# A change to a kernel

A Trainium2 kernel in Tile. Each change is traced through the code before it is run; then its result is given, and at the end why.

## The inputs

From the reference program:

~~~python
D_MODEL = 1024
BATCH = 1
SEQ = 256
DEPTH = 2
CHUNK = 64
DN_HEADS = 8
DN_DK = 128
DN_DV = 128
DN_WIDTH = DN_HEADS * DN_DK
CONV_K = 4
SA_HEADS = 8
SA_HD = 128
SA_WIDTH = SA_HEADS * SA_HD
IDX_HEADS = 8
IDX_HD = 64
TOPK_MAX = 256
Q_BLOCK = 128
XA_HEADS = 4
XA_HD = 256
XA_WIDTH = XA_HEADS * XA_HD
N_MEM = 256
ROPE_THETA = 500000.0
ROPE_DIV = 4
D_FF = ((8 * D_MODEL // 3 + 255) // 256) * 256
N_BRANCH = 3
NORM_EPS = 1e-6
IN_SIZES = (DN_WIDTH, DN_WIDTH, DN_HEADS * DN_DV, DN_HEADS * DN_DV, DN_HEADS, DN_HEADS,
            SA_WIDTH, SA_WIDTH, SA_WIDTH, IDX_HEADS * IDX_HD, IDX_HD, IDX_HEADS,
            XA_WIDTH, N_BRANCH * D_MODEL)
N_IN = sum(IN_SIZES)
GRID_W = 64
CTX_LEN = 256
N_EVEN = (DEPTH + 1) // 2
N_ODD = DEPTH // 2
N_MOD = 6
EPS = 1e-6
ROPE_BASE = 10000.0
POOL_WINDOWS = (2, 4, 8, 16)
POOL_GROUP = D_MODEL // 16
POOL_WIDTH = POOL_GROUP * len(POOL_WINDOWS)
DIFF_HEAD_DIM = 64
DIFF_V_DIM = 2 * DIFF_HEAD_DIM
MLA_HEADS = D_MODEL // 128
def setup_inputs(seed=0):
    out = dict(first_inputs(seed))
    for name, value in second_inputs(seed + 1).items():
        if name != "x":
            out[name + "_2"] = value
    return out
def setup_inputs(seed=0):
    import zlib
    import numpy as np
    out = dict(_drawn_inputs(seed))
    spreads = {}
    factors = {'norm_mem': 5.749,
     'dn_norm': 3.416,
     'mod_b_2': 2.856,
     'pool_scale_2': 2.674,
     'q_norm_g_2': 5.73,
     'kv_norm_g_2': 4.273}
    for name, (base, spread) in spreads.items():
        noise = np.random.default_rng([zlib.crc32(name.encode()), seed]).standard_normal(out[name].shape)
        drawn = base * np.exp(spread * noise) if base else spread * noise
        out[name] = __import__('jax').numpy.asarray(drawn.astype(out[name].dtype))
    for name, factor in factors.items():
        out[name] = (out[name] * factor).astype(out[name].dtype)
    return out
~~~

## The kernel

This version passes the check below. Parts that the changes do not touch are left out, as marked.

~~~python
import math
from contextlib import ExitStack, contextmanager
import numpy as np
import concourse.bass as bass
import concourse.tile as tile
from concourse import mybir
F32 = mybir.dt.float32
F32R = mybir.dt.float32r
I32 = mybir.dt.int32
AF = mybir.ActivationFunctionType
OP = mybir.AluOpType
AX = mybir.AxisListType
PSUM = bass.MemoryType.PSUM
P = 128
# ... lines 15 to 19 left out
FF = 2816
# ... lines 21 to 28 left out
CST_SECOND = ["trif", "slot", "axcos", "axsin", "invcnt", "half"]
def _constants():
    i = np.arange(P)
    f = np.float32
    same = (i[:, None] // 64) == (i[None, :] // 64)
# ... lines 34 to 40 left out
    for s in (1, 2, 4, 8, 16, 32):
        pair = (i[:, None] // (2 * s)) == (i[None, :] // (2 * s))
        c[f"lev{s}"] = (pair & ((i[None, :] // s) % 2 == 1) & ((i[:, None] // s) % 2 == 0)).astype(f)
# ... lines 44 to 52 left out
    c["slot"] = np.tile(i.astype(f)[None], (P, 1))
# ... lines 54 to 59 left out
    ct = np.concatenate([cos[0], cos[0], cos[1], cos[1]], axis=1)
    st = np.concatenate([-sin[0], sin[0], -sin[1], sin[1]], axis=1)
# ... lines 62 to 64 left out
    for g, w in enumerate((2, 4, 8, 16)):
        n = np.clip(t + w // 2, 0, S) - np.clip(t - w // 2, 0, S)
        cnt[(g % 2) * 64:(g % 2) * 64 + 64, g // 2] = (1.0 / n).astype(f)
    c["invcnt"] = cnt.reshape(P, 2 * S)
    half = np.zeros((P, 2), f)
    half[:64, 0] = 1.0
    half[64:, 1] = 1.0
    c["half"] = half
    off, table, parts = 0, {}, []
    for k in CST_ALL + CST_FIRST + CST_SECOND:
        table[k] = (off, c[k].shape[1])
        parts.append(c[k])
        off += c[k].shape[1]
    return table, np.ascontiguousarray(np.concatenate(parts, axis=1).astype(f))
CST_AT, CST = _constants()
class Acts:
    def __init__(self, n=256):
# ... lines 82 to 87 stand in the diff
        s = slice(j * 256, (j + 1) * 256)
        for k in self.hi_at:
            X.hi_at[k], X.lo_at[k] = self.hi_at[k][:, s], self.lo_at[k][:, s]
        return X
    def hi(self, k):
        return self.hi_at[k]
    def lo(self, k):
        return self.lo_at[k]
    def put(self, i, hi, lo):
        for b in range(2):
            s = slice(b * 256, (b + 1) * 256)
            self.hi_at[2 * i + b], self.lo_at[2 * i + b] = hi[:, s], lo[:, s]
def halves(ap):
# ... lines 101 to 107 left out
def spread(col, n, m):
    return col[:, :, None].to_broadcast([P, n, m])
class Kernel:
# ... lines 111 to 122 left out
    BUFS = {"x": 4, "c": 4, "h": 8, "u": 16, "o": 12, "d": 22, "w": 5, "e": 4}
    PS_BUFS = {"mm": 4, "pa": 3, "md": 1}
    def __init__(self, ctx, tc, I, out, dbg=None):
        self.ctx, self.tc, self.nc, self.I, self.out, self.dbg = ctx, tc, tc.nc, I, out, dbg
# ... lines 127 to 129 left out
        self.wp = e(tc.tile_pool(name="wts", bufs=1))
        self.up = e(tc.tile_pool(name="uni", bufs=1))
# ... lines 132 to 139 left out
    def nm(self, s):
        self.n += 1
        return f"{s}_{self.n}"
    def U(self, tag, dt=F32):
        return self.up.tile([P, 512], dt, name=self.nm(tag), tag=tag, bufs=self.BUFS[tag])
    def tmp(self, tag, shape, dt=F32, bufs=2):
        return self.sp.tile(shape, dt, name=self.nm(tag), tag=tag, bufs=bufs)
    def one(self, name, shape, dt=F32):
        return self.fp.tile(shape, dt, name=name, tag=name)
    def ps(self, tag):
        return self.pp.tile([P, 512], F32, name=self.nm(tag), tag=tag, bufs=self.PS_BUFS[tag])
    def mm(self, out, lhsT, rhs, start, stop):
        self.nc.tensor.matmul(out, lhsT, rhs, start=start, stop=stop, skip_group_check=True)
    def tr(self, out, in_, start=True, stop=True):
        n = in_.shape[0]
        self.nc.tensor.matmul(out, in_, self.c["ident"][:n, :n], start=start, stop=stop,
                              is_transpose=True, skip_group_check=True)
    def tt(self, out, a, b, op):
        self.nc.vector.tensor_tensor(out, a, b, op=op)
    def ts(self, out, a, s1, s2=None, op0=OP.mult, op1=None):
        if op1 is None:
            self.nc.vector.tensor_scalar(out, a, s1, None, op0=op0)
        else:
            self.nc.vector.tensor_scalar(out, a, s1, s2, op0=op0, op1=op1)
    def stt(self, out, a, s, b, op0, op1, accum=None):
        self.nc.vector.scalar_tensor_tensor(out, a, s, b, op0=op0, op1=op1, accum_out=accum)
    def act(self, out, in_, func, bias=0.0, scale=1.0, accum=None):
        kw = {}
        if accum is not None:
            kw["accum_out"] = accum
        self.nc.scalar.activation(out, in_, func, bias=bias, scale=scale, **kw)
    def fill(self, n):
        drip, self.drip = self.drip, 0
        for _ in range(n):
# ... lines 174 to 177 left out
    def later(self, n):
        at = self.tc.cur_priority
        self.tc.cur_priority = at + n
        yield
        self.tc.cur_priority = at
    @contextmanager
    def along(self, steps, rate):
        kept = self.todo, self.drip, self.owed, self.cap
        self.todo, self.drip, self.owed, self.cap = steps, rate, 0, 99
        yield
        self.todo, self.drip, self.owed, self.cap = kept
        for _ in steps:
# ... lines 190 to 198 left out
    def split(self, hi, lo, src):
        self.nc.scalar.copy(hi, src)
        self.tt(lo, src, hi.bitcast(F32), OP.subtract)
    def pairs(self, units, tag, low=None):
        X = Acts()
        for i, x in enumerate(units):
# ... lines 205 to 208 left out
    def rsqrt(self, v, n):
        i = self.tmp("rs_i", [P, 16], I32)[:, :n]
        self.nc.vector.tensor_scalar(i, v.bitcast(I32), 1, None, op0=OP.logical_shift_right)
        yi = self.tmp("rs_y", [P, 16], I32)[:, :n]
        self.ts(yi, i, -1.0, float(0x5F3759DF), OP.mult, OP.add)
        y = yi.bitcast(F32)
        for _ in range(3):
# ... lines 216 to 224 left out
    def load_consts(self, pool, key, names):
        o = CST_AT[names[0]][0]
        n = sum(CST_AT[k][1] for k in names)
        t = pool.tile([P, n], F32, name=f"cst_{key}", tag=f"cst_{key}")
# ... lines 229 to 232 left out
    def load_vectors(self, pool, key, vecs):
        at, r = {}, 0
        rows = []
        for names, ap in vecs:
            names = [names] if isinstance(names, str) else names
            n = ap.shape[0]
            for i, name in enumerate(names):
                at[name] = r + i * n // len(names)
            rows.append((r, n, ap))
            r += n
        cols = pool.tile([P, r], F32, name=f"vec_{key}", tag=f"vec_{key}")
        for g in range(0, r, P):
            ge = min(r, g + P)
            rt = self.U("e")[:, 0:P]
            for (o, n, ap) in rows:
# ... lines 248 to 250 left out
            pt = self.ps("pa")
            self.tr(pt[:, :ge - g], rt[:ge - g, :])
            self.nc.vector.tensor_copy(cols[:, g:ge], pt[:, :ge - g])
        return lambda name, k=0, n=1: cols[:, at[name] + k:at[name] + k + n]
    def granules(self, w, KC, segs):
        nc = self.nc
        segs = [(w,) + sg if len(sg) == 2 else sg for sg in segs]
        cw = sum(sg[2] for sg in segs)
        step, sub = max(1, self.GRAN // cw), max(1, self.SUB // cw)
        for k0 in range(0, KC, step):
            nk = min(step, KC - k0)
            raw = self.wp.tile([P, nk, cw], F32, name=self.nm("raw"), tag="raw", bufs=self.W_BUFS[0])
            o = 0
            for (ws, c0, n) in segs:
                nc.sync.dma_start(raw[:, :, o:o + n],
                                  ws[k0 * P:(k0 + nk) * P, c0:c0 + n].rearrange("(k p) n -> p k n", p=P))
                o += n
            for s0 in range(0, nk, sub):
                ns = min(sub, nk - s0)
                part = raw[:, s0:s0 + ns]
                h = self.wp.tile([P, ns, cw], F32R, name=self.nm("wh"), tag="wh", bufs=self.W_BUFS[1])
                l = self.wp.tile([P, ns, cw], F32R, name=self.nm("wl"), tag="wl", bufs=self.W_BUFS[2])
                with self.tc.high_priority(self.AHEAD):
                    nc.scalar.copy(h, part)
                    self.tt(l, part, h.bitcast(F32), OP.subtract)
                yield k0 + s0, ns, h, l
# ... lines 277 to 280 left out
    def lin_fm(self, w, KC, X, segs, evict):
        N = X.n
        nf = sum(sg[-1] for sg in segs) // P
        pb = 512 // N
        nb = nf // pb
        tags = ["mm"] * nb
        if N == 512:
            self.flip = not self.flip
            if self.flip:
                tags = ["pa", "pa", "pa", "md"][:nb]
        ps = [self.ps(t) for t in tags]
        for k0, nk, h, l in self.granules(w, KC, segs):
            for kk in range(nk):
                k = k0 + kk
                xh, xl = X.hi(k), X.lo(k)
                for f in range(nf):
                    b, q = divmod(f, pb)
                    o = ps[b][:, q * N:(q + 1) * N]
                    fs = slice(f * P, f * P + P)
                    self.mm(o, h[:, kk, fs], xh, k == 0 and q == 0, False)
                    self.mm(o, l[:, kk, fs], xh, False, False)
                    self.mm(o, h[:, kk, fs], xl, False, k == KC - 1 and q == pb - 1)
        for b in range(nb):
            evict(b, ps[b])
# ... lines 305 to 311 stand in the diff
            for kk in range(nk):
# ... lines 313 to 321 stand in the diff
            if k0 + nk < KC:
                yield True
        for i, t in enumerate(toks):
            evict(t, ps[i])
        yield True
    def inv_rms(self, units, width):
        ps = self.ps("pa")
        acc = self.U("w")
        self.act(acc, units[0], AF.Square)
        for x in units[1:]:
            sq = self.U("w")
            self.act(sq, x, AF.Square)
            self.tt(acc, acc, sq, OP.add)
# ... lines 335 to 343 left out
        rb = self.ps("pa")
# ... lines 345 to 350 left out
    def norm_plain(self, units, gain):
        rb = self.inv_rms_rows(units, D)
        for i, x in enumerate(units):
            for b, h in enumerate(halves(x)):
                self.stt(h, h, gain(2 * i + b), rb[:, 0:256], OP.mult, OP.mult)
    def norm(self, units, gain, tag):
        rb = self.inv_rms_rows(units, D)
        X = Acts()
        for i, x in enumerate(units):
            hf = self.U("w")
            for b, (d, h) in enumerate(zip(halves(hf), halves(x))):
# ... lines 362 to 366 left out
    def norm_late(self, units, gain, tag):
        X = Acts()
        for i, x in enumerate(units):
            hi, lo = self.U(tag, F32R), self.U(tag, F32R)
            for b in range(2):
                h = halves(hi)[b]
                self.act(h, halves(x)[b], AF.Copy, scale=gain(2 * i + b))
                self.stt(halves(lo)[b], halves(x)[b], gain(2 * i + b), h.bitcast(F32), OP.mult, OP.subtract)
            X.put(i, hi, lo)
        rb = self.inv_rms_rows(units, D)
        X.inv = self.tmp("inv", [P, 256], bufs=1)
# ... lines 378 to 386 left out
    def to_fm(self, raws, tag):
        units = [self.U(tag) for _ in range(4)]
        for t in range(2):
            for hf in range(2):
                pt = self.ps("pa")
                for b in range(4):
                    self.tr(pt[:, b * P:(b + 1) * P], raws[t, hf][:, b * P:(b + 1) * P], b == 0, b == 3)
                for i in range(2):
                    dst = units[hf * 2 + i].rearrange("p (b t) -> p b t", b=2)[:, :, t * P:(t + 1) * P]
                    src = heads(pt[:, i * 256:(i + 1) * 256], 2)
                    if i:
                        self.nc.scalar.copy(dst, src)
                    else:
                        self.nc.vector.tensor_copy(dst, src)
# ... lines 401 to 403 left out
    def residual(self, w, KC, X, x):
        for c in range(2):
            def ev(b, ps, c=c):
                self.tt(x[c * 2 + b], x[c * 2 + b], ps, OP.add)
            self.lin_fm(w, KC, X, [(c * 512, 512)], ev)
    def swiglu_in(self, gate, up, X, tag, c0=0, c1=FF // 256, alone=0):
        A = Acts(X.n)
        nu = X.n // 256
        def finish(c, b, g, u, out):
            th, t2 = self.U("e"), self.U("e")
            if X.inv is not None:
                inv = X.inv[:, None, :].to_broadcast([P, 2, 256])
# ... lines 416 to 418 left out
            self.act(th, g, AF.Tanh, scale=0.5)
            self.stt(th, th, 1.0, g, OP.add, OP.mult)
            if X.inv is not None:
                self.tt(heads(th, 2), heads(th, 2), inv, OP.mult)
            self.tt(t2, th, u, OP.mult)
            hi, lo = out
            self.act(hi, t2, AF.Copy, scale=0.5)
            self.stt(lo, t2, 0.5, hi.bitcast(F32), OP.mult, OP.subtract)
        segs_of = lambda c: [(gate[0], gate[1] + c * 256, 256), (up[0], up[1] + c * 256, 256)]
        pairs = {}
        if nu == 2:
            for c in range(c0, c1):
                pairs[c] = [[self.U(tag, F32R) for _ in range(2)] for _ in range(2)]
                for b in range(2):
                    k = (c - c0) * 2 + b
                    A.hi_at[k], A.lo_at[k] = pairs[c][b]
        for j in (1, 0):
            for c in range(c0, c0 + alone):
                got = []
                def ev(b, ps, got=got, j=j, c=c):
                    got.append(ps)
# ... lines 440 to 443 left out
                self.lin_fm(None, KD, X.part(j), segs_of(c), ev)
        for c in range(c0 + alone, c1):
            segs = segs_of(c)
            got = []
            def ev(b, ps, c=c):
                got.append(ps)
                if b < nu:
                    return
                if nu == 1:
                    out = self.U(tag, F32R), self.U(tag, F32R)
                    A.put(c - c0, *out)
# ... lines 455 to 457 left out
            self.lin_fm(None, KD, X, segs, ev)
        return A
    def finish_half(self, g, u, q, out):
        e = self.U("e")
        th, t2 = halves(e)
        g, u = halves(g)[q], halves(u)[q]
        hi, lo = out
        self.act(th, g, AF.Tanh, scale=0.5)
        self.stt(th, th, 1.0, g, OP.add, OP.mult)
        self.tt(t2, th, u, OP.mult)
        self.act(hi, t2, AF.Copy, scale=0.5)
        self.stt(lo, t2, 0.5, hi.bitcast(F32), OP.mult, OP.subtract)
    def first_block(self):
        nc, I = self.nc, self.I
# ... lines 472 to 482 left out
            self.fp = es.enter_context(self.tc.tile_pool(name="first", bufs=1))
# ... lines 484 to 496 left out
    def layer(self, l, x, X, mem):
        I = self.I
        W = I["w_in"][l]
# ... lines 500 to 517 left out
        U = self.dsa_proj(l, X, W)
        oxa, odn = self.pairs(oxa, "d"), self.pairs(odn, "d", "o")
        at = self.tc.cur_priority
# ... lines 521 to 529 left out
        X = self.norm_late(x, lambda k: self.vec(f"ffn{l}", k), "h")
        A = self.swiglu_in((I["w_ffn_in"][l], 0), (I["w_ffn_in"][l], FF), X, "d")
# ... lines 532 to 539 left out
        X = self.norm(x, lambda k: self.vec(f"mix{l + 1}", k), "h") if l + 1 < DEPTH else None
        return X, mem
    def rope_tables(self):
        nc = self.nc
        pi = self.fp.tile([P, 2], I32, name="pos_i", tag="pos_i")
        src = self.I["positions"][0]
# ... lines 546 to 548 left out
        room = self.U("w")
        at = [0]
        def col():
# ... lines 552 to 594 left out
    def dn_setup(self, l, X, W):
        nc, I = self.nc, self.I
        ba = self.tmp("ba", [P, 2, 16])
        self.sq = {}
        def ev(t, ps):
# ... lines 600 to 609 left out
        room = self.U("w")
# ... lines 611 to 629 left out
        ps = self.ps("pa")
# ... lines 631 to 646 left out
    def dn_gate(self, l, hg, X, W):
        def ev(t, ps):
            th = self.U("e")
# ... lines 650 to 654 left out
    def dn_project(self, l, hg, X, W, steps):
        nc = self.nc
        self.kvq = {}
        for which in (1, 2, 0):
            units = []
            def ev(b, ps, which=which, units=units):
# ... lines 661 to 668 left out
                th = self.U("e")
# ... lines 670 to 676 left out
        ps = self.ps("pa")
        n = 0
        for a, name in enumerate("kq"):
            for b, x in enumerate(self.kvq[name]):
                sq = self.U("w")
                self.act(sq, x, AF.Square)
                for q in range(2):
                    for t in range(2):
                        col = a * 8 + t * 4 + b * 2 + q
# ... lines 686 to 692 left out
    def dn_solve(self, l, hg):
# ... lines 694 to 700 left out
        for t in range(2):
            g = {"rq": rkq[:, 8 + t * 4:12 + t * 4]}
            def src(x, h):
                return blk(x, h)[:, t * P:(t + 1) * P]
            pt = self.ps("pa")
# ... lines 706 to 709 left out
            pt = self.ps("pa")
# ... lines 711 to 714 left out
            pt = self.ps("pa")
# ... lines 716 to 719 left out
            gb = self.ps("pa")
# ... lines 721 to 737 left out
            gb2 = self.ps("pa")
# ... lines 739 to 745 left out
            pa = self.ps("pa")
# ... lines 747 to 750 left out
            pg = self.ps("pa")
# ... lines 752 to 759 left out
            pt = self.ps("pa")
# ... lines 761 to 770 left out
                px = self.ps("pa")
# ... lines 772 to 775 left out
                pu = self.ps("pa")
# ... lines 777 to 779 left out
                    pt = self.ps("pa")
# ... lines 781 to 787 left out
    def dn_scan(self, l, hg, grp, odn):
# ... lines 789 to 794 left out
        for t in range(2):
# ... lines 796 to 805 left out
            pw = self.ps("pa")
# ... lines 807 to 810 left out
            pv = self.ps("pa")
            for h in range(4):
                self.mm(pv[:, S4[h]], g["U"][:, S4[h]], g["vb"][:, S4[h]], h == 0, False)
            po = self.ps("pa")
# ... lines 815 to 826 left out
                    psn = self.ps("pa")
# ... lines 828 to 834 left out
            junk = d()
# ... lines 836 to 848 left out
            pt = self.ps("pa")
# ... lines 850 to 857 left out
    def rope(self, x1, x2, cos, sin, shape):
        n = math.prod(shape[1:])
        room = self.U("w")
# ... lines 861 to 871 left out
        U = {}
# ... lines 873 to 902 left out
            pt = self.ps("pa")
# ... lines 904 to 907 left out
            pt = self.ps("pa")
# ... lines 909 to 918 left out
                ps = self.ps("pa")
# ... lines 920 to 944 left out
    def dsa_attn(self, l, U, sel):
        nc = self.nc
        osa = []
        scale = 128 ** -0.5
        parts = ((0, slice(0, 128)), (1, slice(128, 384)))
# ... lines 950 to 958 left out
                    pt = self.ps("pa")
# ... lines 960 to 967 left out
                po = self.ps("pa")
# ... lines 969 to 971 left out
                    ps = self.ps("pa")
# ... lines 973 to 987 left out
                    pt = self.ps("pa")
# ... lines 989 to 1004 left out
    def mem_kv(self, l, Xm, mk, mv):
        nc = self.nc
        Wm = self.I["w_mem_kv"][l]
        for cc in range(2):
            def ev(b, ps):
# ... lines 1010 to 1014 left out
        for cc in range(2):
            def ev(t, ps, cc=cc):
# ... lines 1017 to 1020 left out
    def mem_attn(self, l, X, W, kv):
# ... lines 1022 to 1024 left out
        for cc in range(2):
            def ev(b, ps):
# ... lines 1027 to 1031 left out
        scale = 256 ** -0.5
        for h in range(4):
# ... lines 1034 to 1056 left out
            for dh in range(2):
                col = h * 256 + dh * P
# ... lines 1059 to 1066 left out
    def merge(self, l, X, W, n, br, o):
        I = self.I
# ... lines 1069 to 1074 left out
        gates = {}
        for cc in range(2):
            def ev(b, ps, cc=cc):
# ... lines 1078 to 1082 left out
        for cc in range(2):
            def ev(b, ps, cc=cc):
# ... lines 1085 to 1099 left out
    def modulation(self):
        nc, I = self.nc, self.I
        self.mods = []
        c2 = self.cond("c", 0, 16)
        th = self.tmp("cth", [P, 16], bufs=1)
        self.act(th, c2, AF.Tanh, scale=0.5)
# ... lines 1106 to 1108 left out
        for g in range(2):
            hi = cT[:, :, 2 * g:2 * g + 1]
            src = th[:, g * 8:g * 8 + 8].rearrange("p (k o) -> p k o", o=1)
            nc.scalar.copy(hi, src)
            self.tt(cT[:, :, 2 * g + 1:2 * g + 2], src, hi.bitcast(F32), OP.subtract)
        for i in range(DEPTH):
# ... lines 1115 to 1117 left out
            for ch in range(12):
# ... lines 1119 to 1126 left out
                row = self.U("e")
# ... lines 1128 to 1131 left out
                pair = ps[:, 0:16].rearrange("p (b o s) -> p b o s", b=4, o=2)
# ... lines 1133 to 1143 left out
    def norm_mod(self, i, which, units, j, tag, whole=False, r=None):
# ... lines 1145 to 1149 left out
        X, out = Acts(), []
# ... lines 1151 to 1168 left out
    def gated_residual(self, i, which, w, KC, X, units, j):
        self.need(i, which * 6 + 5)
        mod = self.mods[i][0]
        gate = lambda k, j: mod[:, which * 24 + 16 + k, j:j + 1]
        for c in range(2):
            def ev(b, ps, c=c):
# ... lines 1175 to 1180 left out
        X = Acts(512)
# ... lines 1182 to 1207 left out
    def second_block(self, x):
        nc, I = self.nc, self.I
        lat = x
        with ExitStack() as es:
            self.fp = es.enter_context(self.tc.tile_pool(name="second", bufs=1))
# ... lines 1213 to 1242 left out
            parts = ((0, 4), (4, 7), (7, 11))
            rows = lambda a, b: (wd[a * 256:b * 256], (b - a) * 2)
            A = [None] * 3
# ... lines 1246 to 1264 left out
                pt = self.ps("pa")
# ... lines 1266 to 1274 left out
        nc, I = self.nc, self.I
# ... lines 1276 to 1294 left out
    def even_proj(self, j, X, M, tag):
        nc = self.nc
        W = self.I["even_w_in_2"][0]
        qk = {}
        for cc in (4, 5, 0, 2, 1, 3):
            def ev(t, ps, cc=cc):
# ... lines 1301 to 1313 left out
                pt = self.ps("pa")
# ... lines 1315 to 1326 left out
    def pool_branch(self, W, X, M, tag):
        nc = self.nc
        def ev(_, ps):
            L = 272
            hi, lo = self.U(tag, F32R), self.U(tag, F32R)
            pp = self.ps("pa")
            for b in range(2):
# ... lines 1334 to 1342 left out
                pair = (s2, s4)
                if b == 1:
                    s8 = step(s4, 4, 268, 2, 2)
                    s16 = step(s8, 8, 264, 4, 4)
                    pair = (s8, s16)
# ... lines 1348 to 1361 left out
    def even_attn(self, j, M, tag):
        nc = self.nc
        scale = 64 ** -0.5
        streams = (1,) if j else (0, 1)
        k0, nk = (256, 256) if j else (0, 512)
        ns = nk // P
        vt = [(st, t) for st in streams for t in range(2)]
        for hp in range(3):
            po = self.ps("pa")
# ... lines 1371 to 1378 left out
                        ps = self.ps("mm")
# ... lines 1380 to 1392 left out
                    pt = self.ps("pa")
# ... lines 1394 to 1403 left out
            junk = self.U("w")
# ... lines 1405 to 1414 left out
            pt = self.ps("pa")
# ... lines 1416 to 1422 left out
    def odd_layer(self, lat, X):
        nc, I, c = self.nc, self.I, self.c
        W = I["odd_w_in_2"][0]
        def scaled(ps, n, tag):
            ss = self.tmp("ess", [P, 4])[:, 0:1]
            junk = self.U("w")
# ... lines 1429 to 1435 left out
        def ev(t, ps):
# ... lines 1437 to 1458 left out
            pt = self.ps("pa")
# ... lines 1460 to 1471 left out
            pt = self.ps("pa")
# ... lines 1473 to 1481 left out
            pt = self.ps("pa")
# ... lines 1483 to 1488 left out
        for cc in range(4):
            qt = {}
            def ev(t, ps):
# ... lines 1492 to 1496 left out
            pt, pr = self.ps("pa"), self.ps("pa")
# ... lines 1498 to 1510 left out
        for hp in range(4):
            pk = [self.ps("mm") for _ in range(2)]
            pv = [self.ps("mm") for _ in range(2)]
            for k0, nk, h, l in self.granules(I["w_ukv_2"][0], 2, [(hp * 512, 512)]):
                for kk in range(nk):
                    k = k0 + kk
                    for a in range(2):
                        fs = slice(a * 256, a * 256 + P)
                        self.mm(pk[a], h[:, kk, fs], KV.hi(k), k == 0, False)
                        self.mm(pk[a], l[:, kk, fs], KV.hi(k), False, False)
                        self.mm(pk[a], h[:, kk, fs], KV.lo(k), False, k == 1)
                    hv, lv = (heads(x[:, kk], 2)[:, :, P:] for x in (h, l))
                    for t in range(4):
                        o = heads(halves(pv[t // 2])[t % 2], 2)
                        s = slice(t * P, (t + 1) * P)
# ... lines 1526 to 1528 left out
            kT.append([self.U("d") for _ in range(2)])
            vv.append([self.U("d") for _ in range(2)])
            for a in range(2):
                nc.scalar.copy(kT[hp][a], pk[a])
                nc.vector.tensor_copy(vv[hp][a], pv[a])
        self.moe_setup()
        scale = 192 ** -0.5
        O = Acts()
        for hp in range(4):
            po = self.ps("md")
            for a in range(2):
                for t in range(2):
                    s = slice(a * 256 + t * P, a * 256 + (t + 1) * P)
                    ps = self.ps("mm")
# ... lines 1543 to 1545 left out
                    nc.vector.tensor_reduce(out=mx, in_=ps, op=OP.max, axis=AX.X)
                    self.ts(mx, mx, -scale)
                    sm = self.tmp("esm", [P, 2], bufs=6)[:, 0:1]
                    p = self.U("u")
                    self.act(p, ps, AF.Exp, bias=mx, scale=scale, accum=sm)
                    nc.vector.reciprocal(sm, sm)
                    self.ts(p, p, sm)
                    pt = self.ps("pa")
                    for n in range(4):
                        self.tr(pt[:, n * P:(n + 1) * P], p[:, n * P:(n + 1) * P], n == 0, n == 3)
                    pT = self.U("w")
                    nc.scalar.copy(pT, pt)
# ... lines 1558 to 1566 left out
        self.dump("lato", [((i,), t) for i, t in enumerate(lat)])
        self.moe(lat)
    def moe_setup(self):
        nc, I, c = self.nc, self.I, self.c
        one = self.one
        rw = one("rw", [P, 8, 8])
# ... lines 1573 to 1575 left out
        shift = mod[:, 24:32, 0:1].to_broadcast([P, 8, 8])
        rws = one("rws", [P, 8, 8])
        self.tt(rws, rw, shift, OP.mult)
        rsum = one("rsum", [P, 8])
        nc.vector.tensor_reduce(out=rsum, in_=rws.rearrange("p k e -> p e k"), op=OP.add, axis=AX.X)
        rwg = one("rwg", [P, 8, 8])
        self.tt(rwg, rw, gains[1][:, :, 0:1].to_broadcast([P, 8, 8]), OP.mult)
        bias = one("rbias", [P, 8])
        ps = self.ps("pa")
        self.mm(ps[:, 0:8], c["ones"], rsum, True, True)
        nc.vector.tensor_copy(bias, ps[:, 0:8])
        shr = [self.U("u") for _ in range(2)]
        for hf in range(2):
# ... lines 1589 to 1591 left out
            ps = self.ps("pa")
            self.mm(ps, c["ones"], dg, True, True)
            nc.scalar.copy(shr[hf], ps)
        self.router = rwg, bias, shr
    def moe(self, lat):
        nc, I, c = self.nc, self.I, self.c
        one = self.one
        rwg, bias, shr = self.router
        gains = self.mods[1][1]
        with self.tc.high_priority(self.ROUTE):
            r = self.inv_rms(lat, D)
            ps = self.ps("pa")
# ... lines 1604 to 1606 left out
            nc.scalar.copy(raw, ps[0:8, 0:256])
            ps = self.ps("pa")
            for t in range(2):
                self.tr(ps[:, t * 8:t * 8 + 8], raw[:, t * P:(t + 1) * P], t == 0, t == 1)
            rows = {}
            for hf in range(2):
                ys = [self.U("u") for _ in range(2)]
                for i, y in enumerate(ys):
                    for b in range(2):
                        k = hf * 4 + i * 2 + b
                        self.act(halves(y)[b], blk(lat, k), AF.Copy, scale=gains[1][:, k, 0:1])
                for t in range(2):
                    pt = rows[t, hf] = self.ps("mm")
                    for b in range(4):
                        self.tr(pt[:, b * P:(b + 1) * P], blk(ys, b)[:, t * P:(t + 1) * P], b == 0, b == 3)
            lgs = one("lgs", [P, 2, 8])
            for t in range(2):
                self.stt(lgs[:, t], ps[:, t * 8:t * 8 + 8], r[:, t:t + 1], bias, OP.mult, OP.add)
            sel = one("sel", [P, 2, 8])
            wt = one("wt", [P, 2, 8])
            for t in range(2):
                lg = lgs[:, t]
                mx = self.tmp("emx", [P, 2], bufs=6)[:, 0:1]
                nc.vector.tensor_reduce(out=mx, in_=lg, op=OP.max, axis=AX.X)
# ... lines 1631 to 1633 left out
                self.act(pr, lg, AF.Exp, bias=mx, accum=sm)
# ... lines 1635 to 1638 left out
                top = self.tmp("top", [P, 8])
                nc.gpsimd.memset(top, -5.0)
                nc.vector.tensor_copy(top[:, 0:2], m8[:, 0:2])
                rep = self.tmp("rep", [P, 8])
                nc.vector.match_replace(rep, top, pr, -1.0)
# ... lines 1644 to 1648 left out
            pp = self.ps("pa")
            self.mm(pp[:, 0:16], c["trif"], sel.rearrange("p t e -> p (t e)"), True, False)
            self.mm(pp[:, 8:16], c["ones"], sel[:, 0], False, True)
            pos = one("pos", [P, 2, 8])
            self.tt(pos.rearrange("p t e -> p (t e)"), pp[:, 0:16], sel.rearrange("p t e -> p (t e)"), OP.mult)
            self.ts(pos, pos, -1.0, None, OP.add)
            cnt = self.ps("pa")
            for t in range(2):
                self.mm(cnt[:, 0:8], c["ones"], sel[:, t], t == 0, t == 1)
            th, tl = {}, {}
            for t, hf in rows:
                y = self.U("w")
                self.stt(y, rows[t, hf], r[:, t:t + 1], shr[hf], OP.mult, OP.add)
                hi, lo = self.U("o", F32R), self.U("o", F32R)
                self.split(hi, lo, y)
                th[t, hf], tl[t, hf] = hi, lo
            def slots(cols):
                n = P * len(cols)
                G = []
                for t in range(2):
                    g = self.U("c", F32R)[:, 0:n]
                    for q, col in enumerate(cols):
                        self.ts(g[:, q * P:(q + 1) * P], c["slot"], col[0][t], None, OP.is_equal)
# ... lines 1672 to 1677 stand in the diff
        nc.vector.tensor_copy(tab[:, 2:4], wt)
        nc.vector.tensor_copy(tab[:, 4], cnt[:, 0:8])
# ... lines 1680 to 1715 stand in the diff
            e = nc.values_load(infoi[0:1, col:col + 1], engines=(mybir.EngineType.SP,), min_val=0, max_val=7)
            return [I[w][0, bass.ds(e, 1)].rearrange("o k n -> (o k) n") for w in names]
        def cols(j):
            return [tab[:, t, j:j + 1] for t in range(2)], [tab[:, 2 + t, j:j + 1] for t in range(2)]
        second = one("second", [P, 2])
# ... lines 1721 to 1727 stand in the diff
        self.AHEAD = ahead
        self.cap = 99
        self.todo = most_chosen()
# ... lines 1731 to 1751 stand in the diff
        more(0)
    def gather(self, th, tl, G, n):
        xs = Acts(n)
        for i in range(4):
            tiles = []
            for parts in (th, tl):
                ps = self.ps("pa")
                y = self.U("u", F32R)
                for q in range(2):
                    k = 2 * i + q
                    for t in range(2):
                        self.mm(ps[:, q * n:(q + 1) * n], parts[t, k // 4][:, (k % 4) * P:(k % 4 + 1) * P], G[t],
                                q == 0 and t == 0, q == 1 and t == 1)
                self.nc.scalar.copy(y[:, :2 * n], ps[:, :2 * n])
                tiles.append(y)
            for q in range(2):
                k = 2 * i + q
                xs.hi_at[k], xs.lo_at[k] = (y[:, q * n:(q + 1) * n] for y in tiles)
        return xs
    def expert(self, lat, W, tiles):
        for _ in self.expert_steps(lat, W, tiles, ((0, 6),), "e"):
            pass
    def expert_steps(self, lat, W, tiles, spans, tag):
        nc = self.nc
        gate2 = lambda k: self.mods[1][0][:, 40 + k, 0:1]
        rows = [(xs, q) for xs, q, _, _ in tiles]
        ws, GT = [], []
        for _, _, G, wts in tiles:
            pw = self.ps("pa")
            for t in range(2):
                self.mm(pw[:, 0:1], G[t].bitcast(F32), wts[t], t == 0, t == 1)
            w = self.tmp("ws", [P, 1], bufs=4)
            nc.vector.tensor_copy(w, pw[:, 0:1])
            ws.append(w)
            pt = self.ps("pa")
            for t in range(2):
                self.tr(pt[:, t * P:(t + 1) * P], G[t].bitcast(F32), t == 0, t == 1)
            g = self.U(tag, F32R)[:, 0:256]
            nc.scalar.copy(g, pt[:, 0:256])
            GT.append(g)
        yield True
        for j0, j1 in spans:
            A = [Acts(P) for _ in tiles]
            for j in range(j0, j1):
# ... lines 1796 to 1820 stand in the diff
            down = W[2][j0 * 512:min(j1 * 512, FF), :]
            for cc in range(2):
                parts = []
                def ev(_, ps, cc=cc, parts=parts):
                    hi, lo = self.U("h", F32R), self.U("h", F32R)
                    w = ws[len(parts)][:, 0:1]
                    self.act(hi, ps, AF.Copy, scale=w)
                    self.stt(lo, ps, w, hi.bitcast(F32), OP.mult, OP.subtract)
                    parts.append((hi, lo))
                    if len(parts) < len(tiles):
                        return
                    ops = [(p, g) for pair, g in zip(parts, GT) for p in pair]
                    for b in range(2):
                        po = self.ps("pa")
                        for q in range(2):
                            fs = slice((b * 2 + q) * P, (b * 2 + q + 1) * P)
                            for n, (p, g) in enumerate(ops):
                                self.mm(halves(po)[q], p[:, fs], g, q == 0 and n == 0, q == 1 and n == len(ops) - 1)
                        for q in range(2):
# ... lines 1840 to 1846 stand in the diff
    k.second_block(k.first_block())
_INS = ['x', 'mem', 'positions', 'norm_mix', 'norm_mem', 'w_in', 'b_gate', 'conv_w', 'a_log', 'dt_bias', 'dn_norm',
        'w_mem_kv', 'w_branch', 'w_out', 'norm_ffn', 'w_ffn_in', 'w_ffn_out', 'norm_final', 'c_2', 'ctx_2', 'c_ctx_2',
        'norm1_g_2', 'norm2_g_2', 'mod_w_2', 'mod_b_2', 'even_w_in_2', 'pool_w_2', 'pool_scale_2', 'lambda_q1_2',
        'lambda_k1_2', 'lambda_q2_2', 'lambda_k2_2', 'even_w_out_2', 'ffn_w_gate_2', 'ffn_w_up_2', 'ffn_w_down_2',
        'odd_w_in_2', 'q_norm_g_2', 'kv_norm_g_2', 'w_uq_2', 'w_ukv_2', 'odd_w_out_2', 'router_w_2', 'moe_w_gate_2',
        'moe_w_up_2', 'moe_w_down_2', 'final_norm_g_2']
def kernel(**inputs):
    import concourse.bacc as _bacc
    from concourse.bass_utils import run_bass_kernel_spmd as _run
    nc = _bacc.Bacc("TRN2", target_bir_lowering=False, num_devices=1)
    arrays, args = {}, {}
    for name, a in [(n, inputs[n]) for n in _INS] + [("cst", CST)]:
        a = np.ascontiguousarray(a)
        arrays[f"in_{name}_dram"] = a
        args[name] = nc.dram_tensor(f"in_{name}_dram", a.shape, mybir.dt.from_np(a.dtype), kind="ExternalInput").ap()
# ... lines 1863 to 1867 left out
~~~

## The check

Each version is built for the chip and then run in the instruction-level simulator with its race detector on. The run must end, and the outputs must be finite and agree with the reference within bounds. A version can fail by a data race, a semaphore race, a deadlock, NaN or inf, wrong values, a read of memory that it has not written, or a refusal by the build. The simulator fills memory that was never written with NaN and refuses most reads of bytes that still belong to an earlier tile. Tile gives a tile its slot at its first write; tiles of one tag take their slots in the order in which the code first writes them, while other ready work may be reordered; a deadlock over slots is found when the kernel is built.

## Change 1, to the kernel above

~~~diff
--- before.py
+++ after.py
@@ -82,6 +82,7 @@
         self.n = n
         self.hi_at = {}
         self.lo_at = {}
+        self.both_at = {}
         self.inv = None
     def part(self, j):
         X = Acts()
@@ -305,7 +306,7 @@
     def lin_tm(self, w, KC, X, toks, segs, evict):
         for _ in self.steps_tm(w, KC, X, toks, segs, evict):
             pass
-    def steps_tm(self, w, KC, X, toks, segs, evict, k1=0):
+    def steps_tm(self, w, KC, X, toks, segs, evict):
         cw = sum(sg[-1] for sg in segs)
         ps = [self.ps("mm") for _ in toks]
         for k0, nk, h, l in self.granules(w, KC, segs):
@@ -313,9 +314,13 @@
                 k = k0 + kk
                 for i, t in enumerate(toks):
                     A, t = t if X is None else (X, t)
-                    xh = A.hi(k1 + k)[:, t * P:(t + 1) * P]
-                    xl = A.lo(k1 + k)[:, t * P:(t + 1) * P]
                     o = ps[i][:, :cw]
+                    if A.both_at:
+                        self.mm(o, A.both_at[k], h[:, kk], k == 0, False)
+                        self.mm(o, A.both_at[k], l[:, kk], False, k == KC - 1)
+                        continue
+                    xh = A.hi(k)[:, t * P:(t + 1) * P]
+                    xl = A.lo(k)[:, t * P:(t + 1) * P]
                     self.mm(o, xh, h[:, kk], k == 0, False)
                     self.mm(o, xh, l[:, kk], False, False)
                     self.mm(o, xl, h[:, kk], False, k == KC - 1)
@@ -1672,6 +1677,26 @@
                     G.append(g)
                 xs = self.gather(th, tl, G, n)
                 return [(xs, q, [g[:, q * P:(q + 1) * P] for g in G], col[1]) for q, col in enumerate(cols)]
+            def slots64(col):
+                G = []
+                for t in range(2):
+                    g = self.U("c", F32R)[:, 0:P]
+                    for q in range(2):
+                        self.ts(g[:, q * 64:(q + 1) * 64], c["slot"][:, 0:64], col[0][t], None, OP.is_equal)
+                    G.append(g)
+                xs = Acts(64)
+                for i in range(2):
+                    ps = self.ps("pa")
+                    for b in range(4):
+                        for q, parts in enumerate((th, tl)):
+                            for t in range(2):
+                                self.mm(ps[:, b * P + q * 64:b * P + (q + 1) * 64], parts[t, i][:, b * P:(b + 1) * P],
+                                        G[t][:, 0:64], b == 0 and q == 0 and t == 0, b == 3 and q == 1 and t == 1)
+                    y = self.U("u", F32R)
+                    nc.scalar.copy(y, ps)
+                    for b in range(4):
+                        xs.both_at[4 * i + b] = y[:, b * P:(b + 1) * P]
+                return xs, 0, G, col[1]
             zero = slots([([pos[:, t, 0:1] for t in range(2)], [wt[:, t, 0:1] for t in range(2)])])
         tab = one("tab", [P, 6, 8])
         nc.vector.tensor_copy(tab[:, 0:2], pos)
@@ -1680,36 +1705,42 @@
         nc.vector.tensor_copy(tab[:, 5], c["slot"][:, 0:8])
         self.dump("pos", [((), tab[:, 0:2])])
         self.dump("wt", [((), wt)])
-        key = one("key", [P, 8])
-        nc.gpsimd.memset(key, -1.0)
-        self.stt(key[:, 1:8], tab[:, 4, 1:8], 8.0, tab[:, 5, 1:8], OP.mult, OP.subtract)
-        big = one("big", [P, 1])
-        nc.vector.tensor_reduce(out=big, in_=key, op=OP.max, axis=AX.X)
-        top1 = one("top1", [P, 8])
-        self.ts(top1, key, big, None, OP.is_equal)
-        hot1 = top1[:, None, :].to_broadcast([P, 6, 8])
-        swap = one("swap", [P, 6, 8])
-        first = one("first", [P, 6])
-        self.tt(swap, tab, hot1, OP.mult)
-        nc.vector.tensor_reduce(out=first, in_=swap, op=OP.add, axis=AX.X)
-        self.tt(swap, tab[:, :, 1:2].to_broadcast([P, 6, 8]), tab, OP.subtract)
-        self.tt(swap, swap, hot1, OP.mult)
-        self.tt(tab, tab, swap, OP.add)
-        nc.vector.tensor_copy(tab[:, :, 1], first)
+        def exchange(key, j, name):
+            big = one(f"big{name}", [P, 1])
+            nc.vector.tensor_reduce(out=big, in_=key, op=OP.max, axis=AX.X)
+            top1 = one(f"top{name}", [P, 8])
+            self.ts(top1, key, big, None, OP.is_equal)
+            hot1 = top1[:, None, :].to_broadcast([P, 6, 8])
+            swap = one(f"swap{name}", [P, 6, 8])
+            first = one(f"first{name}", [P, 6])
+            self.tt(swap, tab, hot1, OP.mult)
+            nc.vector.tensor_reduce(out=first, in_=swap, op=OP.add, axis=AX.X)
+            self.tt(swap, tab[:, :, j:j + 1].to_broadcast([P, 6, 8]), tab, OP.subtract)
+            self.tt(swap, swap, hot1, OP.mult)
+            self.tt(tab, tab, swap, OP.add)
+            nc.vector.tensor_copy(tab[:, :, j], first)
+        key = one("key", [P, 2, 8])
+        nc.gpsimd.memset(key, -1e6)
+        self.stt(key[:, 0, 1:8], tab[:, 4, 1:8], 8.0, tab[:, 5, 1:8], OP.mult, OP.subtract)
+        exchange(key[:, 0], 1, "a")
+        self.stt(key[:, 1, 2:8], tab[:, 4, 2:8], -8.0, tab[:, 5, 2:8], OP.mult, OP.subtract)
+        exchange(key[:, 1], 7, "b")
+        room = one("room", [P, 8])
+        for j, n in ((slice(0, 8), P), (slice(1, 2), 192), (slice(7, 8), 64)):
+            nc.gpsimd.memset(room[:, j], float(n))
         over = one("over", [P, 8])
-        self.ts(over, tab[:, 4], float(P), None, OP.is_gt)
-        nc.gpsimd.memset(over[:, 1:2], 0.0)
+        self.tt(over, tab[:, 4], room, OP.is_gt)
         rank = one("rank", [P, 8])
         nc.vector.tensor_tensor_scan(rank, c["ones"][:, 0:8], over, 0.0, op0=OP.mult, op1=OP.add)
-        hot = one("hot", [P, 2, 8])
-        info = one("info", [P, 11])
+        hot = one("hot", [P, 3, 8])
+        info = one("info", [P, 12])
         nc.vector.tensor_copy(info[:, 0:8], tab[:, 5])
         nc.vector.tensor_copy(info[:, 8:9], rank[:, 7:8])
-        for q in range(2):
+        for q in range(3):
             junk = self.tmp("jk", [P, 8])
             self.stt(hot[:, q], rank, float(q + 1), over, OP.is_equal, OP.mult)
             self.stt(junk, hot[:, q], 1.0, tab[:, 5], OP.mult, OP.mult, accum=info[:, q + 9:q + 10])
-        infoi = one("infoi", [P, 11], I32)
+        infoi = one("infoi", [P, 12], I32)
         nc.vector.tensor_copy(infoi, info)
         names = ("moe_w_gate_2", "moe_w_up_2", "moe_w_down_2")
         def weights(col):
@@ -1721,7 +1752,7 @@
         self.ts(second, tab[:, 0:2, 1], -float(P), None, OP.add)
         def most_chosen():
             w = weights(1)
-            tiles = slots([cols(1), ([second[:, t:t + 1] for t in range(2)], cols(1)[1])])
+            tiles = slots([cols(1)]) + [slots64(([second[:, t:t + 1] for t in range(2)], cols(1)[1]))]
             yield from self.expert_steps(lat, w, tiles, ((0, 2), (2, 4), (4, 6)), "w")
         ahead, self.AHEAD = self.AHEAD, 0
         self.need(1, 11)
@@ -1731,21 +1762,22 @@
         self.drip, self.owed = self.HOT
         self.expert(lat, [I[w][0, 0] for w in names], zero)
         for j in (2, 4, 6):
-            for q, tile_ in enumerate(slots([cols(j), cols(j + 1)])):
+            pair = slots([cols(j), cols(j + 1)]) if j < 6 else slots([cols(6)]) + [slots64(cols(7))]
+            for q, tile_ in enumerate(pair):
                 self.expert(lat, weights(j + q), [tile_])
         self.drip = 0
         for _ in self.todo:
             pass
-        n_over = nc.values_load(infoi[0:1, 8:9], min_val=0, max_val=2)
+        n_over = nc.values_load(infoi[0:1, 8:9], min_val=0, max_val=3)
         def more(r):
-            if r == 2:
+            if r == 3:
                 return
             with self.tc.If(n_over > r):
-                mine = one("mine", [P, 4])
-                for q in range(4):
+                mine = one(f"mine{r}", [P, 5])
+                for q, row in enumerate([tab[:, q] for q in range(4)] + [room]):
                     junk = self.tmp("jk", [P, 8])
-                    self.stt(junk, hot[:, r], 1.0, tab[:, q], OP.mult, OP.mult, accum=mine[:, q:q + 1])
-                self.ts(mine[:, 0:2], mine[:, 0:2], -float(P), None, OP.add)
+                    self.stt(junk, hot[:, r], 1.0, row, OP.mult, OP.mult, accum=mine[:, q:q + 1])
+                self.tt(mine[:, 0:2], mine[:, 0:2], mine[:, 4:5].to_broadcast([P, 2]), OP.subtract)
                 col = [mine[:, t:t + 1] for t in range(2)], [mine[:, 2 + t:3 + t] for t in range(2)]
                 self.expert(lat, weights(9 + r), slots([col]))
                 more(r + 1)
@@ -1796,25 +1828,42 @@
                 n = min(512, FF - j * 512)
                 k0 = (j - j0) * 4
                 gates = []
-                def gate(_, ps, n=n, gates=gates):
-                    s = self.U(tag)[:, :n]
-                    self.act(s, ps[:, :n], AF.Tanh, scale=0.5)
-                    self.stt(s, s, 1.0, ps[:, :n], OP.add, OP.mult)
+                def whole(t, ps, n=n):
+                    if not t[0].both_at:
+                        return ps[:, :n]
+                    s = self.U(tag)[0:64, :n]
+                    nc.scalar.copy(s, ps[64:128, :n])
+                    self.tt(s, s, ps[0:64, :n], OP.add)
+                    return s
+                def gate(t, ps, n=n, gates=gates, whole=whole):
+                    g = whole(t, ps)
+                    s = self.U(tag)[0:g.shape[0], :n]
+                    self.act(s, g, AF.Tanh, scale=0.5)
+                    self.stt(s, s, 1.0, g, OP.add, OP.mult)
                     gates.append(s)
-                def up(t, ps, n=n, gates=gates, k0=k0):
+                def up(t, ps, n=n, gates=gates, k0=k0, whole=whole):
                     s = gates.pop(0)
-                    self.tt(s, s, ps[:, :n], OP.mult)
+                    self.tt(s, s, whole(t, ps), OP.mult)
                     pt = self.ps("pa")
-                    for b in range(n // P):
-                        self.tr(pt[:, b * P:(b + 1) * P], s[:, b * P:(b + 1) * P], b == 0, b == n // P - 1)
+                    m, a, nb = s.shape[0], A[rows.index(t)], n // P
+                    for b in range(nb):
+                        self.tr(pt[:, b * m:(b + 1) * m], s[:, b * P:(b + 1) * P], b == 0, b == nb - 1)
+                    if m == 64:
+                        d = self.U("d", F32R)[:, :n]
+                        hi, lo = (d.rearrange("p (b s c) -> p b s c", b=nb, s=2)[:, :, q] for q in range(2))
+                        src = pt[:, :nb * 64].rearrange("p (b c) -> p b c", b=nb)
+                        self.act(hi, src, AF.Copy, scale=0.5)
+                        self.stt(lo, src, 0.5, hi.bitcast(F32), OP.mult, OP.subtract)
+                        for b in range(nb):
+                            a.both_at[k0 + b] = d[:, b * P:(b + 1) * P]
+                        return
                     if n == 512:
                         hi, lo = self.U("d", F32R), self.U("d", F32R)
                     else:
                         hi, lo = halves(self.U("d", F32R))
                     self.act(hi, pt[:, :n], AF.Copy, scale=0.5)
                     self.stt(lo, pt[:, :n], 0.5, hi.bitcast(F32), OP.mult, OP.subtract)
-                    a = A[rows.index(t)]
-                    for b in range(n // P):
+                    for b in range(nb):
                         a.hi_at[k0 + b], a.lo_at[k0 + b] = hi[:, b * P:(b + 1) * P], lo[:, b * P:(b + 1) * P]
                 yield from self.steps_tm(W[0], KD, None, rows, [(j * 512, n)], gate)
                 yield from self.steps_tm(W[1], KD, None, rows, [(j * 512, n)], up)
@@ -1840,7 +1889,7 @@
                             k = cc * 4 + b * 2 + q
                             xk = blk(lat, k)
                             self.stt(xk, halves(po)[q], gate2(k), xk, OP.mult, OP.add)
-                yield from self.steps_tm(down, len(A[0].hi_at), None, [(a, 0) for a in A], [(cc * 512, 512)], ev)
+                yield from self.steps_tm(down, len(A[0].hi_at or A[0].both_at), None, [(a, 0) for a in A], [(cc * 512, 512)], ev)
 def first_then_second(ctx, tc, I, out, dbg=None):
     k = Kernel(ctx, tc, I, out, dbg)
     k.load_consts(k.cp, "all", CST_ALL)
~~~

### Trace

1. Hunks in order.
 - `Acts` gains `both_at`.
 - `steps_tm` loses `k1` and gains a branch with two matmuls per `k`, using one stationary block `both_at[k]`.
 - `slots64` is new: two "c" tiles, two "pa" banks, two "u" tiles.
 - `exchange` replaces the single swap and runs twice (columns 1 and 7). `key` is [P,2,8]; `room` is new; `hot`, `info` and `infoi` grow by one entry.
 - `most_chosen` uses `slots([cols(1)]) + [slots64(...)]`.
 - The j = 6 pair uses `slots([cols(6)]) + [slots64(cols(7))]`. `n_over` goes up to 3, `mine{r}` gets five columns.
 - `whole`, `gate` and `up` handle 64-row tiles; the `down` length uses `hi_at or both_at`.
 - `BUFS` and `PS_BUFS` are not touched.

2. `slots64` values. `G[t]` is a one-hot of 64 slots written twice, in columns 0..63 and 64..127. The gather writes `ps[:, b * P + q * 64:b * P + (q + 1) * 64]`. For i=0, b=0: columns 0..63 hold hi, 64..127 hold lo. For b=3, q=1: 448..511. Only the first matmul has start. The Trainium skill's PSUM page says later groups in disjoint columns of the bank find cleared bits and overwrite, then accumulate, so t=0 overwrites and t=1 adds. `both_at[4 * i + b]` covers k = 0..7, and `parts[t, i]` is the half that holds k. The values are correct.

3. `steps_tm`. With `both_at[k]` [128,128] stationary, output rows 0..63 are hi tokens and 64..127 lo tokens. `whole` copies `ps[64:128, :n]` to partitions 0..63 by ScalarE, then adds `ps[0:64, :n]`. That add has one PSUM and one SBUF input, which is legal, and both start at partition 0. The copy changes start partition between input and output; the Trainium skill does not forbid it. No printed caller passes `k1`.

4. `up`, 64 rows. `tr` takes `s[:, b*P..]` of [64,128] with `ident[:64,:64]` and writes [128,64] at `b * m`. For n = 512, nb = 4, columns 0..255 are written and `pt[:, :nb * 64]` reads exactly them. For the last j, n = 2816 − 2560 = 256, nb = 2, reading 0..127. `d` viewed as (b s c) has c = 64, so each 128-column block is [hi | lo], fully written. In `down`, the output again has hi and lo rows. `GT` is the transpose of the doubled one-hot, and `pw` gives the weight in both halves, so the scatter adds the two. Correct.

5. Routing table. Column 0 of `key[:, 0]` stays −1e6, and so do columns 0 and 1 of `key[:, 1]`. Indices in row 5 make the keys distinct, so `top1` has one hit. Could more than three overflow? The 256 tokens give 512 choices; more than 192, 128 and 128 leaves at most 61, below the 64 needed by the fourth. Three is enough. `mine[:, 4:5]` is the room of the chosen expert, so the extra pass starts at the first dropped slot. `over` is rewritten wholly by `tt`; `room` is written over all eight columns first. Closed.

6. Tag "w" (5 slots) in `most_chosen`. Two `GT` are held through all spans. In `gate`, row 0 holds one `s`; row 1 needs the `whole` tile and its own `s`: 2 + 1 + 2 = 5. In `up`, at most one of each again. It fits exactly. Tag "e" for the j = 6 pair needs `GT`, `whole`, `s`: three of four.

7. Tag "c" (4). `slots` takes two and `slots64` two. Zero's two are read in the opening part of `expert_steps`, ahead of the gate loop. If `most_chosen` starts after that, four are available. At j = 6 the four fit, once j = 4's are read.

8. Tag "u" (16). `gather` writes `y = self.U("u", F32R)` for four `i` and two `parts`: eight tiles, whatever `n` is. With n = 128 each tile is half used but still takes a slot. They are read by every gate and up pass, so they live until the last `j` of the last span.
 - Before: zero 8 + `most_chosen` 8 (both columns share n = 256) = 16. This fills the tag exactly.
 - After: `most_chosen` holds 8 from `slots([cols(1)])` and 2 from `slots64`, ten in all, and zero still holds 8. The sum is 18.

9. Does the overlap occur? `self.todo = most_chosen()` precedes `self.drip, self.owed = self.HOT` and `self.expert(lat, [I[w][0, 0] for w in names], zero)`. The body of `fill` and the value of `HOT` are left out, but the drip is set so that steps of `most_chosen` go out inside the experts. If it starts during zero's gate and up passes, the two `y` of `slots64` want slots whose tiles zero reads later in the code.

10. Can the scheduler work around it? The next steps of `most_chosen` open two "mm" tiles. The second row's first matmul needs `A.both_at[0]`, hence the blocked `y`. Zero's next "mm" tile comes later in code, and tiles of one tag are first written in code order, so it waits behind that one. Zero's remaining up and gate passes cannot start, and its xs is not released. The cycle is: `y` waits on zero's xs, zero's xs on zero's "mm", that "mm" on the row-1 "mm", and that on `y`.

11. Would a late start avoid it? Once zero's xs is free, `slots([cols(2), cols(3)])` needs 8 while `most_chosen` holds 10: 18 again, unless the drip has already finished its last span. The missing two tiles are the last of the pair's gather (k = 6, 7). Expert 2's passes stall there, holding weight slots and "mm" banks that `most_chosen` needs to reach its last read. Only a drip that misses zero's gate and up passes and never overlaps the pairs' xs would escape.

12. Weighing. Arithmetic, shapes, partitions and operands close. The one count that does not is tag "u": 18 tiles against 16, where the former count was exactly 16. It leads to a slot cycle, which the build finds. Uncertainty remains because `fill` and `HOT` are not printed. The forecast is a deadlock over the slots of "u", met while the drip of `most_chosen` overlaps zero's expert or the following pair.

Verdict before the run: it deadlocks (chance of passing: 30 in 100).

### Result

The version deadlocked.

~~~text
DeadlockException: Deadlock detected!
Tile u_6550_29344 (needed by I-29345, InstTensorCopy from kernel.py::1696) is waiting for a slot of tag 'u' of pool 'uni' (bufs=16); all of that tag's slots are held by u_6425_28881, u_6427_28888, u_6429_28895, u_6431_28902, u_6433_28909, u_6435_28916, u_6437_28923, u_6439_28930, u_6532_29266, u_6534_29273, u_6536_29280, u_6538_29287, u_6540_29294, u_6542_29301, u_6544_29308, u_6546_29315.
Tile wh_6607_29525 (needed by I-29527, InstTensorCopy from kernel.py::275) is waiting for a slot of tag 'wh' of pool 'wts' (bufs=5); all of that tag's slots are held by wh_6583_29448, wh_6598_29495, wh_6600_29502, wh_6603_29511, wh_6605_29518.
Tile c_8774_36725 (needed by I-36726, InstTensorScalarPtr from kernel.py::162) is waiting for a slot of tag 'c' of pool 'uni' (bufs=4); all of that tag's slots are held by c_6956_30681, c_6957_30684, c_7866_33703, c_7867_33706.
Tile raw_6631_29604 (needed by I-29605, InstDMACopy from kernel.py::266) is waiting for a slot of tag 'raw' of pool 'wts' (bufs=5); all of that tag's slots are held by raw_6582_29446, raw_6609_29534, raw_6614_29550, raw_6623_29577, raw_6628_29593.
If the tiles on a line above must be live at the same time, raise bufs= for their tag or give some of them another tag.
  line 1913, in kernel: with tile.TileContext(nc) as tc, ExitStack() as ctx:
~~~

## Trying a fix

Step 8 found this: `u_6550` is the first `y` of `slots64`, and the sixteen holders are zero's eight and `most_chosen`'s eight from `gather`. The other lines likely follow. Packing `hi` and `lo` into one tile at n = 128 also covers step 11's pairs.

~~~diff
--- before.py
+++ after.py
@@ -1789,5 +1789,5 @@
             for parts in (th, tl):
                 ps = self.ps("pa")
-                y = self.U("u", F32R)
+                y = tiles[0][:, 2 * n:] if tiles and n == P else self.U("u", F32R)
                 for q in range(2):
                     k = 2 * i + q
~~~

A one-column gather now fills four whole tiles. Zero needs 4 and `most_chosen` 4 + 2, so 10 of 16; beside a pair's 8 it is 14. No buffer is added. The halves are disjoint columns 0..255 and 256..511. What remains is tag "w", exactly five, and any wrong value that the deadlock hid; the counts favour a pass. Chance of passing: 77 in 100.

The patched version passed the check.

The pass confirms that the count of "u" was the fault: with one-column gathers packed, the build orders the program and the outputs agree; the patched version was not run on a chip. The patch cures the shortage and keeps every part of the change; a packed pair's slot frees only once both halves are read. Raising `"u": 16` to 18 would supply the slots too, if space allows. That the other waits were consequences agrees with the pass.

## Why change 1 failed

The deciding rule is that tiles that must be live together must fit their tag's `bufs`, here 16 in `BUFS`, and that a tile counts as one slot however little of it is used. Before the change both columns of `most_chosen` shared one gather at n = 256, so its eight and zero's eight filled the tag without passing it. A full tag alone only makes the next tile wait; here the wait has no end, because zero's eight are not released while the `y` of `slots64` waits.

On a chip. The build stops while the instructions are being ordered, so no program exists and nothing reaches a chip.

The trace in hindsight. The forecast was right, and step 8 decided it. The result settles step 9's doubt, since the drip did run during zero's expert.

Step 5, "the 64 needed by the fourth": the test is `OP.is_gt` against 64, so 65 is needed; 61 still falls short. It also counted only the case with column 1 over. Without it, four over would include at least three of columns 0 and 2 to 6 above 128, two of them among columns 2 to 6; column 1, the largest of columns 1 to 7, would then be above 128 too, and four counts above 128 need 516 of 512, so three stands.

Steps 9 to 11 rested on `fill` and `HOT`, which are left out. Step 10's link through "mm" is a wait for the order of first writes and not for a slot. The message lists only waits for slots, so it neither shows nor excludes that link, and the full "wh" and "raw" tags may follow from it. Step 11's later overlap was not reached by the failing build; the patched version passed with room for it. The waits on "c" likely come from the j loop's pairs and agree with step 7.

To carry over. When a change alters how many tiles of a tag are written while others are live, count the tiles, not the columns used in them, and sum them against the tag's `bufs`. Where the sum is larger, check that the holders can be released without the tile that waits; if they cannot, the build deadlocks.
